# Final residual update and output stores spread over the Vector, Scalar, GpSimd and Sync engines

A Trainium2 kernel in raw Bass, reviewed for correctness before it was run.

## The reference

~~~python
import math
import jax, jax.numpy as jnp
from jax import lax
import numpy as np
D_MODEL = 2048
BATCH = 1
SEQ = 256
DEPTH = 1
HEAD_DIM = 64
SWA_HEADS = 16
SWA_KV_HEADS = 2
SWA_WINDOW = 128
DSA_HEADS = 8
DSA_KV_RANK = 128
IDX_HEADS = 8
IDX_DIM = 64
DSA_TOPK_MAX = 256
QBLOCK = 128
RET_HEADS = 8
RET_CHUNK = 128
A_WIDTH = SWA_HEADS * HEAD_DIM
B_WIDTH = DSA_HEADS * HEAD_DIM
C_WIDTH = RET_HEADS * HEAD_DIM
MIX_WIDTH = A_WIDTH + B_WIDTH + C_WIDTH
MIX_COLS = (
    A_WIDTH, SWA_KV_HEADS * HEAD_DIM, SWA_KV_HEADS * HEAD_DIM,
    B_WIDTH, DSA_KV_RANK, IDX_HEADS * IDX_DIM, IDX_DIM, IDX_HEADS,
    C_WIDTH, C_WIDTH, C_WIDTH, C_WIDTH,
)
MIX_IN_WIDTH = sum(MIX_COLS)
MIX_SPLITS = [int(v) for v in np.cumsum(MIX_COLS)[:-1]]
D_FF = 5504
N_MOD = 9
EPS = 1e-6
kernel_name = "hymba_style_swa_dsa_retention_macaron"
def rms_norm(x, g):
    xf = x.astype(jnp.float32)
    y = xf * lax.rsqrt(jnp.mean(xf * xf, axis=-1, keepdims=True) + EPS)
    return (y * g.astype(jnp.float32)).astype(x.dtype)
def alibi_slopes(n):
    return jnp.asarray(2.0 ** (-8.0 * np.arange(1, n + 1) / n), dtype=jnp.float32)
def swiglu(h, w_in, w_out):
    gate, up = jnp.split(h @ w_in, 2, axis=-1)
    return (jax.nn.silu(gate) * up) @ w_out
def swa_attention(q, k, v, sinks):
    b, s, _, dh = q.shape
    w = SWA_WINDOW
    nb = s // w
    g = SWA_HEADS // SWA_KV_HEADS
    f32 = jnp.float32
    qb = q.reshape(b, nb, w, SWA_KV_HEADS, g, dh)
    def band(t):
        prev = jnp.pad(t, ((0, 0), (w, 0), (0, 0), (0, 0)))[:, :s]
        return jnp.concatenate([prev.reshape(b, nb, w, SWA_KV_HEADS, dh),
                                t.reshape(b, nb, w, SWA_KV_HEADS, dh)], axis=2)
    kb, vb = band(k), band(v)
    i = jnp.arange(w)[:, None]
    j = jnp.arange(2 * w)[None, :]
    dist = i - j + w
    key_pos = jnp.arange(nb)[:, None, None] * w - w + j[None]
    valid = (dist >= 0) & (dist < w) & (key_pos >= 0)
    slopes = alibi_slopes(SWA_HEADS).reshape(SWA_KV_HEADS, g)[:, :, None, None, None]
    scores = jnp.einsum('bnihgd,bnjhd->bhgnij', qb, kb).astype(f32) * dh ** -0.5
    scores = jnp.where(valid, scores - slopes * dist.astype(f32), -jnp.inf)
    sink = sinks.astype(f32).reshape(SWA_KV_HEADS, g)[:, :, None, None, None]
    m = jnp.maximum(scores.max(axis=-1, keepdims=True), sink)
    e = jnp.exp(scores - m)
    p = e / (e.sum(axis=-1, keepdims=True) + jnp.exp(sink - m))
    out = jnp.einsum('bhgnij,bnjhd->bnihgd', p.astype(v.dtype), vb)
    return out.reshape(b, s, SWA_HEADS * dh)
def dsa_attention(q, ckv, iq, ik, iw, w_uk, w_uv):
    b, s, _, dh = q.shape
    f32 = jnp.float32
    topk = min(DSA_TOPK_MAX, s // 4)
    nb = s // QBLOCK
    slopes = alibi_slopes(DSA_HEADS)[None, :, None, None]
    q_lat = jnp.einsum('bshd,rhd->bshr', q, w_uk)
    key_pos = jnp.arange(s)
    def to_blocks(t):
        return jnp.moveaxis(t.reshape((b, nb, QBLOCK) + t.shape[2:]), 1, 0)
    def one_block(args):
        blk, ql, iqb, iwb = args
        t = blk * QBLOCK + jnp.arange(QBLOCK)
        logit = jnp.einsum('bthd,bsd->bths', iqb, ik).astype(f32) * IDX_DIM ** -0.5
        score = jnp.einsum('bth,bths->bts', iwb.astype(f32) * IDX_HEADS ** -0.5, jax.nn.relu(logit))
        score = jnp.where(key_pos[None, None, :] <= t[None, :, None], score, -jnp.inf)
        _, idx = lax.top_k(score, topk)
        c_sel = jax.vmap(lambda cc, ii: cc[ii])(ckv, idx)
        att = jnp.einsum('bthr,btkr->bhtk', ql, c_sel).astype(f32) * dh ** -0.5
        dist = (t[:, None] - idx).astype(f32)
        att = att - slopes * dist[:, None]
        att = jnp.where((idx <= t[:, None])[:, None], att, -jnp.inf)
        p = jax.nn.softmax(att, axis=-1)
        return jnp.einsum('bhtk,btkr->bthr', p.astype(c_sel.dtype), c_sel)
    o = lax.map(one_block, (jnp.arange(nb), to_blocks(q_lat), to_blocks(iq), to_blocks(iw)))
    o = jnp.moveaxis(o, 0, 1).reshape(b, s, DSA_HEADS, DSA_KV_RANK)
    return jnp.einsum('bshr,rhd->bshd', o, w_uv).reshape(b, s, DSA_HEADS * dh)
def retention(q, k, v, gate, norm_g):
    b, s, h, dh = q.shape
    f32 = jnp.float32
    cs = RET_CHUNK
    nc = s // cs
    lg = jnp.log(1.0 - 2.0 ** (-5.0 - jnp.arange(h, dtype=f32)))
    i = jnp.arange(cs, dtype=f32)
    diff = i[:, None] - i[None, :]
    inner_decay = jnp.where(diff >= 0, jnp.exp(lg[:, None, None] * jnp.maximum(diff, 0.0)), 0.0)
    q_decay = jnp.exp(lg[None, :] * (i[:, None] + 1.0))[None, :, :, None]
    k_decay = jnp.exp(lg[None, :] * (cs - 1.0 - i[:, None]))[None, :, :, None]
    chunk_decay = jnp.exp(lg * cs)[None, :, None, None]
    def to_chunks(t):
        return jnp.moveaxis(t.reshape(b, nc, cs, h, dh), 1, 0)
    def step(state, xs):
        qc, kc, vc = (t.astype(f32) for t in xs)
        kc = kc * dh ** -0.5
        inner = jnp.einsum('bihd,bjhd->bhij', qc, kc) * inner_decay
        out = jnp.einsum('bhij,bjhd->bihd', inner, vc)
        out = out + jnp.einsum('bihd,bhde->bihe', qc, state) * q_decay
        state = state * chunk_decay + jnp.einsum('bjhd,bjhe->bhde', kc * k_decay, vc)
        return state, out
    state0 = jnp.zeros((b, h, dh, dh), f32)
    _, o = lax.scan(step, state0, (to_chunks(q), to_chunks(k), to_chunks(v)))
    o = jnp.moveaxis(o, 0, 1).reshape(b, s, h, dh)
    mu = jnp.mean(o, axis=-1, keepdims=True)
    var = jnp.mean(jnp.square(o - mu), axis=-1, keepdims=True)
    o = ((o - mu) * lax.rsqrt(var + EPS)).reshape(b, s, h * dh) * norm_g.astype(f32)
    return (o * jax.nn.silu(gate.astype(f32))).astype(q.dtype)
def token_mixer(h, w_in, w_out, sinks, kv_norm, w_uk, w_uv, ret_norm):
    b, s, _ = h.shape
    aq, ak, av, bq, bkv, biq, bik, biw, cq, ck, cv, cg = jnp.split(h @ w_in, MIX_SPLITS, axis=-1)
    def heads(t, n):
        return t.reshape(b, s, n, HEAD_DIM)
    oa = swa_attention(heads(aq, SWA_HEADS), heads(ak, SWA_KV_HEADS), heads(av, SWA_KV_HEADS), sinks)
    ob = dsa_attention(heads(bq, DSA_HEADS), rms_norm(bkv, kv_norm),
                       biq.reshape(b, s, IDX_HEADS, IDX_DIM), bik, biw, w_uk, w_uv)
    oc = retention(heads(cq, RET_HEADS), heads(ck, RET_HEADS), heads(cv, RET_HEADS), cg, ret_norm)
    return jnp.concatenate([oa, ob, oc], axis=-1) @ w_out
def sandwich(x, fn, g_pre, g_post, shift, scale, gate, res_w):
    h = rms_norm(x, g_pre) * (1.0 + scale[:, None]) + shift[:, None]
    y = rms_norm(fn(h), g_post)
    return x + res_w * gate[:, None] * y
def setup_inputs(seed: int = 0) -> dict:
    key = jax.random.key(seed)
    ks = jax.random.split(key, 17)
    f32 = jnp.float32
    nrm = lambda k, shp, sc: jax.random.normal(k, shp, f32) * sc
    return {
        "x": nrm(ks[0], (BATCH, SEQ, D_MODEL), 1.0),
        "c": nrm(ks[1], (BATCH, D_MODEL), 1.0),
        "ada_w": nrm(ks[2], (DEPTH, D_MODEL, N_MOD * D_MODEL), 0.5 * D_MODEL ** -0.5),
        "ada_b": nrm(ks[3], (DEPTH, N_MOD * D_MODEL), 0.01),
        "norm_g": 1.0 + nrm(ks[4], (DEPTH, 6, D_MODEL), 0.05),
        "ffn1_w_in": nrm(ks[5], (DEPTH, D_MODEL, 2 * D_FF), D_MODEL ** -0.5),
        "ffn1_w_out": nrm(ks[6], (DEPTH, D_FF, D_MODEL), D_FF ** -0.5),
        "ffn2_w_in": nrm(ks[7], (DEPTH, D_MODEL, 2 * D_FF), D_MODEL ** -0.5),
        "ffn2_w_out": nrm(ks[8], (DEPTH, D_FF, D_MODEL), D_FF ** -0.5),
        "mix_w_in": nrm(ks[9], (DEPTH, D_MODEL, MIX_IN_WIDTH), D_MODEL ** -0.5),
        "mix_w_out": nrm(ks[10], (DEPTH, MIX_WIDTH, D_MODEL), MIX_WIDTH ** -0.5),
        "swa_sinks": nrm(ks[11], (DEPTH, SWA_HEADS), 1.0),
        "dsa_kv_norm": 1.0 + nrm(ks[12], (DEPTH, DSA_KV_RANK), 0.05),
        "dsa_w_uk": nrm(ks[13], (DEPTH, DSA_KV_RANK, DSA_HEADS, HEAD_DIM), DSA_KV_RANK ** -0.5),
        "dsa_w_uv": nrm(ks[14], (DEPTH, DSA_KV_RANK, DSA_HEADS, HEAD_DIM), DSA_KV_RANK ** -0.5),
        "ret_norm": 1.0 + nrm(ks[15], (DEPTH, C_WIDTH), 0.05),
    }
def reference(x, c, ada_w, ada_b, norm_g, ffn1_w_in, ffn1_w_out, ffn2_w_in, ffn2_w_out,
              mix_w_in, mix_w_out, swa_sinks, dsa_kv_norm, dsa_w_uk, dsa_w_uv, ret_norm):
    cond = jax.nn.silu(c)
    for l in range(DEPTH):
        mod = cond @ ada_w[l] + ada_b[l]
        sh1, sc1, gt1, sh2, sc2, gt2, sh3, sc3, gt3 = jnp.split(mod, N_MOD, axis=-1)
        x = sandwich(x, lambda h: swiglu(h, ffn1_w_in[l], ffn1_w_out[l]),
                     norm_g[l, 0], norm_g[l, 1], sh1, sc1, gt1, 0.5)
        x = sandwich(x, lambda h: token_mixer(h, mix_w_in[l], mix_w_out[l], swa_sinks[l], dsa_kv_norm[l],
                                              dsa_w_uk[l], dsa_w_uv[l], ret_norm[l]),
                     norm_g[l, 2], norm_g[l, 3], sh2, sc2, gt2, 1.0)
        x = sandwich(x, lambda h: swiglu(h, ffn2_w_in[l], ffn2_w_out[l]),
                     norm_g[l, 4], norm_g[l, 5], sh3, sc3, gt3, 0.5)
    return x
_drawn_inputs = setup_inputs
def setup_inputs(seed=0):
    import zlib
    import numpy as np
    out = dict(_drawn_inputs(seed))
    spreads = {}
    factors = {}
    for name, (base, spread) in spreads.items():
        noise = np.random.default_rng([zlib.crc32(name.encode()), seed]).standard_normal(out[name].shape)
        drawn = base * np.exp(spread * noise) if base else spread * noise
        out[name] = __import__('jax').numpy.asarray(drawn.astype(out[name].dtype))
    for name, factor in factors.items():
        out[name] = (out[name] * factor).astype(out[name].dtype)
    return out
~~~

## The kernel before

This version passed the check below.

Parts that the change does not touch are left out, as marked.

~~~python
from contextlib import ExitStack
import numpy as np
import concourse.bass as bass
from concourse import mybir
ALU = mybir.AluOpType
ACT = mybir.ActivationFunctionType
F32 = mybir.dt.float32
F32R = mybir.dt.float32r
AX_X = mybir.AxisListType.X
P = 128
SEQ, D, DFF = 256, 2048, 5504
TILES = SEQ // P
KD = D // P
NB = 512
HD = 64
A_HEADS, A_KV, B_HEADS, C_HEADS = 16, 2, 8, 8
KV_RANK = 128
EPS = 1e-6
BIG = 1e30
COLS = (A_HEADS * HD, A_KV * HD, A_KV * HD, B_HEADS * HD, KV_RANK, B_HEADS * HD, HD, B_HEADS,
        C_HEADS * HD, C_HEADS * HD, C_HEADS * HD, C_HEADS * HD)
AQ, AK, AV, BQ, BKV, BIQ, BIK, BIW, CQ, CK, CV, CG = [sum(COLS[:i]) for i in range(len(COLS))]
MIX_IN = sum(COLS)
TOPK = min(256, SEQ // 4)
FBLOCKS = -(-DFF // NB)
TAIL = DFF - (FBLOCKS - 1) * NB
LOOP = 8
ROWS_AT = (3, 5, 7, 9)
PARTS = (((BKV, NB),), ((AK, 2 * P), (BIQ + 3 * P, P + HD + B_HEADS)), ((AQ, NB),), ((AQ + NB, NB),), ((BQ, NB),),
         ((CQ, NB),), ((CK, NB),), ((CV, NB),), ((CG, NB),))
PBLOCKS = len(PARTS)
PWIDTH = [sum(w for _, w in part) for part in PARTS]
OUT0 = 8 * PBLOCKS
MIX_UNITS = OUT0 + 32
FFN_GROUPS = 3 * FBLOCKS
G_FFN = (0, FFN_GROUPS + PBLOCKS + 4)
G_IN = FFN_GROUPS
G_OUT = G_IN + PBLOCKS
Y_FFN = (0, 4 * FBLOCKS + 16)
Y_OUT = 4 * FBLOCKS
STRIP_CHUNKS = ((0, 4), (4, 4), (8, 4), (12, 2), (14, 2))
STRIPS = len(STRIP_CHUNKS)
FULL = sum(n == 4 for _, n in STRIP_CHUNKS)
OPENING = 3
STRIP_TILES = [2 * n for _, n in STRIP_CHUNKS]
ADA_PRE = sum(STRIP_TILES)
MODS_PRE = ((0, 1), (1, 2))
MODS_LATER = ((3, 2), (4, 3), (6, 2), (7, 3), (2, 1), (5, 0), (8, 3))
SUMMED = (3, 4, 6, 7)
# ... lines 50 to 69 left out
def build(nc, x_in, c_in, ada_w, ada_b, norm_g, f1_in, f1_out, f2_in, f2_out, m_in, m_out, sinks_in,
          kvn_in, uk_in, uv_in, rn_in, consts, out):
    ctx = ExitStack()
    with ctx:
        def sb(name, shape, dt=F32):
            return ctx.enter_context(nc.sbuf_tensor(name, shape, dt))
        def sem(name):
            return ctx.enter_context(nc.semaphore(name))
# ... lines 78 to 157 left out
        ps_g = ctx.enter_context(nc.psum_tensor("ps_g", [P, 2, NB], F32))
        ps_u = ctx.enter_context(nc.psum_tensor("ps_u", [P, 2, NB], F32))
        ps_t = ctx.enter_context(nc.psum_tensor("ps_t", [P, 2, NB], F32))
        ps_y = ctx.enter_context(nc.psum_tensor("ps_y", [P, 2, NB], F32))
# ... lines 162 to 166 left out
        cond_landed, c_landed, x_landed, const_landed = sem("cond_landed"), sem("c_landed"), sem("x_landed"), sem("const_landed")
        cond_raw, xn_first = sem("cond_raw"), sem("xn_first")
        gpost_landed, tab_landed, out_landed = sem("gpost_landed"), sem("tab_landed"), sem("out_landed")
        decay_landed, uv_done, ro_done_head = sem("decay_landed"), sem("uv_done"), sem("ro_done_head")
        turned_done, sums_ready = sem("turned_done"), sem("sums_ready")
        misc_done, misc_copied, s_used = sem("misc_done"), sem("misc_copied"), sem("s_used")
        o_copied, ckv_ready, iq_ready = sem("o_copied"), sem("ckv_ready"), sem("iq_ready")
        bias_landed = sem("bias_landed")
        ident_landed, small_done = sem("ident_landed"), sem("small_done")
        cond_ready, acc_zero, consts_set = sem("cond_ready"), sem("acc_zero"), sem("consts_set")
        early_hi, early_lo = sem("early_hi"), sem("early_lo")
        hi_done, lo_done, pe_used = sem("hi_done"), sem("lo_done"), sem("pe_used")
        ada_done = sem("ada_done")
        silu_done, h_done = sem("silu_done"), sem("h_done")
        ht_done, ht_hi_done, ht_lo_done = sem("ht_done"), sem("ht_hi_done"), sem("ht_lo_done")
        y_added, y_gated, proj_done = sem("y_added"), sem("y_gated"), sem("proj_done")
        cols_done, modcol_done = sem("cols_done"), sem("modcol_done")
        gate_scaled, gbc_done = sem("gate_scaled"), sem("gbc_done")
        gate_hi_done, gate_lo_done = sem("gate_hi_done"), sem("gate_lo_done")
        ysq_done, xsq_done, var_ready, rstd_ready = sem("ysq_done"), sem("xsq_done"), sem("var_ready"), sem("rstd_ready")
        xt_copied = sem("xt_copied")
        y_first, xn_ready = sem("y_first"), sem("xn_ready")
        pe_half = sem("pe_half")
        x_new = sem("x_new")
        xt_done, xt_hi_done, xt_lo_done = sem("xt_done"), sem("xt_hi_done"), sem("xt_lo_done")
        dve_chain, act_chain = sem("dve_chain"), sem("act_chain")
        kdup_done, ckvsq_done = sem("kdup_done"), sem("ckvsq_done")
        s_done, e_done, p_ready = sem("s_done"), sem("e_done"), sem("p_ready")
        pt_done, pt_copied, pv_done = sem("pt_done"), sem("pt_copied"), sem("pv_done")
        ol_copied, o_hi_done, o_lo_done = sem("ol_copied"), sem("o_hi_done"), sem("o_lo_done")
        r_decayed, ro_copied = sem("r_decayed"), sem("ro_copied")
        cent_ready, csq_done, rvar_ready, rrstd_ready = sem("cent_ready"), sem("csq_done"), sem("rvar_ready"), sem("rrstd_ready")
        cgate_done, oc_ready, oct_done = sem("cgate_done"), sem("oc_ready"), sem("oct_done")
        win_v = [w[0].rearrange("(k p) n -> p k n", p=P) for w in (f1_in, f2_in)]
        wout_v = [w[0].rearrange("(k p) n -> p k n", p=P) for w in (f1_out, f2_out)]
        min_v = m_in[0].rearrange("(k p) n -> p k n", p=P)
        mout_v = m_out[0].rearrange("(k p) n -> p k n", p=P)
        ada_v = ada_w[0].rearrange("(k p) n -> k p n", p=P)
        HEADS = A_HEADS + B_HEADS
        def head_at(h):
            return 29 + 3 * (h // 2) + h % 2 if h < A_HEADS else 53 + 2 * (h - A_HEADS)
        LOGITS_AT, RET_AT, ROUND_AT = 21, 71, 35
        MISC = [("iq", 0, 9), ("iq", 1, 10), ("iq", 2, 11), ("iq", 3, 17), ("k", 0, 18), ("k", 1, 19), ("k", 2, 20), ("ckv", 0, 21)]
        MISC += [("aq", c, 25 + c) for c in range(4)] + [("aq", 4 + c, 33 + c) for c in range(4)]
        MISC += [("uk", c, 38 + c) for c in range(2)] + [("bq", c, 41 + c) for c in range(4)]
        MISC += [("ql", h, 45 + h) for h in range(B_HEADS)]
        MISC += [("cq", c, 53 + c) for c in range(4)] + [("ck", c, 57 + c) for c in range(4)]
        def misc_count(kind, i):
            return [m[:2] for m in MISC].index((kind, i)) + 1
# ... lines 216 to 232 left out
        XT_PRE, XT_PART = 8, 12
        SQ_PART = 6
        EARLY_GROUPS = (G_IN, G_FFN[1])
        EARLY_CHUNK = {G_IN: 12, G_FFN[1]: 8}
# ... lines 237 to 240 left out
        GATE_CHUNK = (4, 0, 4)
# ... lines 242 to 261 left out
        def _(sp):
            def load_group(g, src_of):
                for s in range(4):
                    dst, src = src_of(s)
                    sp.wait_ge(lo_done, 8 * g - 8 + 2 * s + 2 + ((0, 2, 1, 0)[s] if g == G_FFN[0] + OPENING else 0))
                    sp.dma_start(dst, src).then_inc(w_landed[s], 16)
            def in_cols(view, col, width):
                return lambda s: (w_raw[:, s, :, 0:width], view[:, 4 * s:4 * s + 4, bass.ds(col, width)])
            def out_rows(view, chunk, chunks):
                return lambda s: (w_raw[:, s, 0:chunks, :], view[:, bass.ds(chunk, chunks), s * NB:(s + 1) * NB])
            def load_gpost(n):
                sp.dma_start(gpost, norm_g[0, 2 * n + 1:2 * n + 2, :].broadcast_to((P, D))).then_inc(gpost_landed, 16)
            def ffn_loads(f):
                g0, win, wout = G_FFN[f], win_v[f], wout_v[f]
# ... lines 276 to 287 left out
                for i in range(LOOP):
                    if i == LOOP - 1:
                        if f == 0:
                            sp.wait_ge(turned_done, 2 * 3)
                        load_gpost(2 * f)
                    hidden(i + 2, g0 + 5 + 3 * i, NB)
                if f == 0:
                    sp.dma_start(dist_a[:, :], consts[:, 128:512]).then_inc(const_landed, 16)
                    sp.dma_start(dist_b[:, :], consts[:, 512:896]).then_inc(const_landed, 16)
                    sp.dma_start(kvg[:, :], kvn_in[0:1, :].broadcast_to((P, KV_RANK))).then_inc(const_landed, 16)
                    sp.dma_start(sink[:, :], sinks_in[0:1, :].broadcast_to((P, A_HEADS))).then_inc(const_landed, 16)
                hidden(FBLOCKS - 1, g0 + 5 + 3 * LOOP, TAIL)
                load_group(g0 + 8 + 3 * LOOP, out_rows(wout, (FBLOCKS - 1) * 4, TAIL // P))
# ... lines 301 to 339 left out
            def load_parts(g, part):
                for s in range(4):
                    sp.wait_ge(lo_done, 8 * g - 8 + 2 * s + 2)
                    at = 0
                    for col, width in part:
                        sp.dma_start(w_raw[:, s, :, at:at + width], min_v[:, 4 * s:4 * s + 4, col:col + width]).then_inc(w_landed[s], 16)
                        at += width
            for b in range(PBLOCKS):
                load_parts(G_IN + b, PARTS[b])
                if b == 0:
                    sp.wait_ge(gate_scaled, 1)
                    load_gpost(1)
                if b == 2:
                    sp.wait_ge(xt_done, 8 * 2)
                    sp.dma_start(w_uk, uk_in[0].rearrange("r h d -> r (h d)")).then_inc(tab_landed, 16)
                    sp.dma_start(w_uv, uv_in[0].rearrange("r h d -> r (h d)")).then_inc(tab_landed, 16)
            for g in range(4):
                load_group(G_OUT + g, out_rows(mout_v, 4 * g, 4))
                if g == 0:
                    sp.wait_ge(misc_done, misc_count("ck", 3))
                    sp.dma_start(decay.rearrange("p h n -> p (h n)"), consts[:, 896:896 + 2048]).then_inc(decay_landed, 16)
                if g == 1:
                    sp.wait_ge(pv_done, HEADS)
                    sp.dma_start(rnorm, rn_in[0:1, :].broadcast_to((P, NB))).then_inc(tab_landed, 16)
            sp.wait_ge(s_done, s_count("ret", C_HEADS - 1))
            ffn_loads(1)
            for q in range(2 * TILES):
                t, cols = q // 2, slice((q % 2) * D // 2, (q % 2 + 1) * D // 2)
                sp.wait_ge(x_new, 4 * TILES + q + 1)
                sp.dma_start(out[0, t * P:(t + 1) * P, cols], x_sb[:, t, cols]).then_inc(out_landed, 16)
            sp.wait_ge(out_landed, 16 * 2 * TILES)
        @block.gpsimd
        def _(pool):
            nc.gpsimd.memset(ones[:, :], 1.0).then_inc(consts_set, 1)
            nc.gpsimd.memset(neghalf[:, :], -0.5).then_inc(consts_set, 1)
            pool.wait_ge(consts_set, 2)
            count = [0]
            def start_acc(mod, pos):
                nc.gpsimd.memset(acc[:, pos, :], 0.0).then_inc(acc_zero, 1)
                count[0] += 1
                pool.wait_ge(acc_zero, count[0])
                pool.dma_start(acc[0:1, pos, :], ada_b[0:1, mod * D:(mod + 1) * D]).then_inc(bias_landed, 16)
                pool.wait_ge(bias_landed, 16 * count[0])
            powers = [0]
            def power(lo, hi):
                powers[0] += 1
                pool.wait_ge(var_ready, powers[0])
                nc.gpsimd.tensor_tensor(rstd[:, lo:hi], ss[:, lo:hi], neghalf[:, 0:hi - lo], ALU.pow).then_inc(rstd_ready, 1)
            def turn_powers(n):
                for t in range(TILES):
                    power(t, t + 1)
                    if n < 2:
                        power(2 + t, 3 + t)
            power(2, 4)
            def load_ada(a):
                mod, k = MODS_LATER[a // KD][0], a % KD
                pool.wait_ge(ada_done, ADA_PRE + a - 1)
                pool.dma_start(ada_raw[:, a % 2, :], ada_v[k, :, mod * D:(mod + 1) * D]).then_inc(ada_later[a % 2], 16)
            pool.wait_ge(lo_done, 8 * (G_FFN[0] + OPENING) - 8)
            load_ada(0)
            load_ada(1)
            pool.wait_ge(modcol_done, STRIPS)
            start_acc(2, 1)
            start_acc(5, 0)
            for a in range(2, ADA_FFN2):
                load_ada(a)
            turn_powers(0)
            power(4, 6)
            pool.wait_ge(rvar_ready, 1)
            nc.gpsimd.tensor_tensor(rstat[:, 2, :], rstat[:, 1, :], neghalf[:, 0:16], ALU.pow).then_inc(rrstd_ready, 1)
            pool.wait_ge(oct_done, 2)
            start_acc(8, 3)
            turn_powers(1)
            for a in range(ADA_FFN2, ADA_FFN2 + KD):
                load_ada(a)
            turn_powers(2)
        @block.scalar
        def _(act):
            act.dma_start(ident[:, :], consts[:, 0:128]).then_inc(ident_landed, 16)
            act.dma_start(mod_rows[:, :], c_in[0].rearrange("(k p) -> k p", p=P)).then_inc(cond_landed, 16)
            for t in range(TILES):
                act.dma_start(x_sb[:, t, :], x_in[0, t * P:(t + 1) * P, :]).then_inc(x_landed, 16)
            for n in range(3):
                act.dma_start(small_rows[n * KD:(n + 1) * KD, :], norm_g[0, 2 * n].rearrange("(k p) -> k p", p=P)).then_inc(c_landed, 16)
            act.dma_start(small_rows[3 * KD:5 * KD, :], ada_b[0, 0:2 * D].rearrange("(k p) -> k p", p=P)).then_inc(c_landed, 16)
            act.dma_start(small_rows[5 * KD:7 * KD, :], ada_b[0, 3 * D:5 * D].rearrange("(k p) -> k p", p=P)).then_inc(c_landed, 16)
            act.dma_start(more_rows[:, :], ada_b[0, 6 * D:8 * D].rearrange("(k p) -> k p", p=P)).then_inc(c_landed, 16)
            act.wait_ge(cond_raw, 1)
            nc.scalar.activation(cond[:, :], ps_y[:, 1, 0:KD], ACT.Silu).then_inc(cond_ready, 1)
            chain = [0]
            def link(ins):
                chain[0] += 1
                ins.then_inc(act_chain, 1)
                act.wait_ge(act_chain, chain[0])
            def hi_group(g, chunks, width, hooks=None, units=range(8)):
                for u in units:
                    s, hf = divmod(u, 2)
                    if hf == 0:
                        act.wait_ge(w_landed[s], landed(g, s))
                    n = min(2, chunks - 2 * hf)
                    need(act, pe_used, 8 * g + u - (7 if g in EARLY_GROUPS and u in (4, 5) else 3))
                    nc.scalar.activation(w_hi[:, u % 4, 0:n, 0:width],
                                         w_raw[:, s, 2 * hf:2 * hf + n, 0:width],
                                         ACT.Copy).then_inc(hi_done, 3 if g in EARLY_GROUPS and u == 2 else 1)
                    for h in (hooks or {}).get(u, ()):
                        h()
            def early_high(g):
                def f():
                    act.wait_ge(w_landed[0], landed(g, 0))
                    act.wait_ge(pe_used, 8 * g - 8)
                    for u in range(2):
                        nc.scalar.activation(early_weights(g, u)[0], w_raw[:, 0, 2 * u:2 * u + 2, :], ACT.Copy).then_inc(early_hi, 1)
                return f
            def gate_high(n, pos, half):
                def f():
                    gate_free(act, n)
                    act.wait_ge(gate_scaled, n + 1)
                    cols = slice(half * D // 2, (half + 1) * D // 2)
                    nc.scalar.activation(gate_parts(n)[0][:, cols], acc[:, pos, cols], ACT.Copy).then_inc(gate_hi_done, 1)
                return f
            def silu_of(j, g, width):
# ... lines 461 to 465 left out
            def ht_hi(j, chunks, dst=hT_hi, ps=ps_t):
                def f():
                    act.wait_ge(ht_done, j + 1)
                    nc.scalar.activation(dst[:, 0:chunks, :],
                                         ps[:, :, :].rearrange("p b (c n) -> p (b c) n", n=SEQ)[:, 0:chunks, :],
                                         ACT.Copy).then_inc(ht_hi_done, 1)
                return f
            def ffn_act(f):
# ... lines 474 to 499 left out
            def first_x_squares():
                for t in range(TILES):
                    act.wait_ge(x_landed, 16 * TILES)
                    nc.scalar.activation(yacc[:, t, :], x_sb[:, t, :], ACT.Square, accum_out=ss[:, 2 + t:3 + t]).then_inc(xsq_done, 1)
                    act.wait_ge(xsq_done, t + 1)
            def x_square(n, t, hf):
                act.wait_ge(x_new, 4 * (n - 1) + 2 * t + hf + 1)
                part = slice(hf * 1024, (hf + 1) * 1024)
                nc.scalar.activation(yacc[:, t, part], x_sb[:, t, part], ACT.Square, accum_out=ssx[:, t, hf:hf + 1]).then_inc(xsq_done, 1)
            def first_xt_hi(b):
                act.wait_ge(modcol_done, 1 + [chunk + n > 2 * b for chunk, n in STRIP_CHUNKS].index(True))
# ... lines 511 to 514 left out
                link(ins)
                nc.scalar.activation(xT_hi[:, 2 * b:2 * b + 2, :], xT_raw[:, 2 * b:2 * b + 2, :], ACT.Copy).then_inc(xt_hi_done, 1)
            def scaled(n, b, out, src, width):
                for c in range(2):
# ... lines 519 to 522 left out
            def xt_hi_part(n, b, t):
# ... lines 524 to 529 left out
                nc.scalar.activation(xT_hi[:, 2 * b:2 * b + 2, t * P:(t + 1) * P], raw.rearrange("p (c n) -> p c n", n=P),
                                     ACT.Copy).then_inc(xt_hi_done, 1)
            def xt_hi_pair(n, b):
                act.wait_ge(xt_done, 8 * n + b + 1)
                act.wait_ge(xt_lo_done, xt_count(n, 3, 0 if b < 6 else 1))
                scaled(n, b, raw_pair(b), xt_pair_bank(b), SEQ)
                nc.scalar.activation(xT_hi[:, 2 * b:2 * b + 2, :], raw_pair(b).rearrange("p (c n) -> p c n", n=SEQ),
                                     ACT.Copy).then_inc(xt_hi_done, 1)
            def turn(n, y0, g, width):
                sq = SQ_PART * n
                for b in range(2):
                    act.wait_ge(y_added, y0 + b + 1)
                    y_square(n, b, 0, 2 * b)
                    y_square(n, b, 1, 2 * b + 1).then_inc(ysq_done, 1)
                act.wait_ge(ysq_done, sq + 2)
                for b in (2, 3):
                    act.wait_ge(y_first, 2 * n + b - 1)
                    y_square(n, b, 0, b - 2).then_inc(ysq_done, 1)
                if g is not None:
                    x_square(n + 1, 0, 0)
                    x_square(n + 1, 0, 1)
                for b in (2, 3):
                    act.wait_ge(y_added, y0 + b + 1)
                    y_square(n, b, 1, b).then_inc(ysq_done, 1)
                if g is None:
                    return
                hi_group(g, 4, width, None, range(2, 4))
                xt_hi_part(n + 1, 0, 0)
                xt_hi_part(n + 1, 1, 0)
                x_square(n + 1, 1, 0)
                xt_hi_part(n + 1, 2, 0)
                x_square(n + 1, 1, 1)
                xt_hi_part(n + 1, 3, 0)
                for b in range(4):
                    xt_hi_part(n + 1, b, 1)
                for b in range(4, 8):
                    hi_group(g, 4, width, None, range(b, b + 1))
                    xt_hi_pair(n + 1, b)
            act.wait_ge(consts_set, 2)
            nc.scalar.activation(ones_r[:, :], ones[:, :], ACT.Copy)
            first_x_squares()
            act.wait_ge(small_done, 1)
            nc.scalar.activation(gpre[:, :, :], ps_y[:, 0, 0:3 * KD].rearrange("p (n k) -> p n k", k=KD), ACT.Copy)
            nc.scalar.activation(bias1[:, :, :], ps_y[:, 0, 3 * KD:9 * KD].rearrange("p (n k) -> p n k", k=KD), ACT.Copy).then_inc(cond_ready, 1)
            act.wait_ge(rstd_ready, 1)
            for t in range(TILES):
                nc.scalar.activation(yacc[:, t, :], x_sb[:, t, :], ACT.Copy, scale=rstd[:, 2 + t:3 + t]).then_inc(xn_first, 1)
            for b in range(8):
                act.wait_ge(xt_done, b + 1 if b < 4 else 8)
                nc.scalar.activation(xT_raw[:, 2 * b:2 * b + 2, :], banks[b].rearrange("p (c n) -> p c n", n=SEQ), ACT.Copy).then_inc(xt_copied, 1)
            act.wait_ge(xt_copied, 8)
            def first_hi(v):
# ... lines 582 to 586 left out
                need(act, pe_used, v - 3)
                nc.scalar.activation(w_hi[:, v % 4, :, :], w_raw[:, q % 4, 2 * hf:2 * hf + 2, :], ACT.Copy).then_inc(hi_done, 1)
            for s in range(STRIPS):
                start, units = first_units(s)
# ... lines 591 to 604 left out
            def proj_out(b):
# ... lines 606 to 623 left out
                if b == 7:
                    act.wait_ge(s_done, s_count("head", A_HEADS - 1))
                    nc.scalar.activation(cv, ps[:, :, :], ACT.Copy).then_inc(proj_done, 1)
                elif b == 8:
                    nc.scalar.activation(cgate, ps[:, :, :], ACT.Silu).then_inc(proj_done, 1)
                else:
                    nc.scalar.activation(stage[:, b % 2, :, 0:PWIDTH[b]], ps[:, :, 0:PWIDTH[b]], ACT.Copy).then_inc(proj_done, 1)
            def latent_squares():
                act.wait_ge(proj_done, 1)
# ... lines 633 to 635 left out
            def misc_copy(kind, i):
# ... lines 637 to 648 left out
                else:
                    dst = {"iq": iqT, "aq": qT_a, "bq": qT_b, "cq": cqT, "ck": ckT}[kind][:, i, :]
                nc.scalar.activation(dst, src, ACT.Copy).then_inc(misc_copied, 1)
            def head_exp(h):
                st = stat[:, h % 2, :]
# ... lines 654 to 661 left out
            def weights_copy(h):
                act.wait_ge(pt_done, h + 1)
                need(act, pv_done, h - 1)
                nc.scalar.activation(pT[:, h % 2, :], ps_y[:, 0, 0:3 * P], ACT.Copy).then_inc(pt_copied, 1)
            def pair_copy(q):
                if q == 0:
# ... lines 668 to 672 left out
                else:
# ... lines 674 to 676 left out
                    src = ps_y[:, 1, SEQ:2 * SEQ]
                nc.scalar.activation(o_raw[:, q % 8, :], src, ACT.Copy).then_inc(o_copied, 1)
            def latent_copy(h):
                act.wait_ge(pv_done, A_HEADS + h + 1)
                need(act, uv_done, h)
                nc.scalar.activation(olatT, ps_y[:, 1, 0:SEQ], ACT.Copy).then_inc(ol_copied, 1)
            def split_hi(q):
                act.wait_ge(o_copied, 2 * q + 2)
                if q >= 2:
                    act.wait_ge(pe_used, 8 * G_OUT)
                dst = hT_hi[:, 2 * q:2 * q + 2, :] if q < 2 else xT_hi[:, 2 * q:2 * q + 2, :]
                nc.scalar.activation(dst, o_raw[:, 2 * q % 8:2 * q % 8 + 2, :], ACT.Copy).then_inc(o_hi_done, 1)
            def retention_copy(half):
                act.wait_ge(ro_done_head, 4 * half + 4)
                nc.scalar.activation(ro[:, :, half * SEQ:(half + 1) * SEQ], ps_y[:, half, :].rearrange("p (t n) -> p t n", t=TILES),
                                     ACT.Copy).then_inc(ro_copied, 1)
            def centred_squares():
                act.wait_ge(cent_ready, 1)
                nc.scalar.activation(csq, cent, ACT.Square).then_inc(csq_done, 1)
            def retention_hi(b):
                act.wait_ge(oct_done, b + 1)
                nc.scalar.activation(xT_hi[:, 12 + 2 * b:14 + 2 * b, :], ps_t[:, b, :].rearrange("p (c n) -> p c n", n=SEQ),
                                     ACT.Copy).then_inc(o_hi_done, 1)
            for u in range(8, MIX_UNITS):
                b = u // 8
# ... lines 702 to 739 left out
        def _(dve):
# ... lines 741 to 757 left out
            def early_low(g):
                def f():
                    for u in range(2):
                        dve.wait_ge(early_hi, 2 * EARLY_GROUPS.index(g) + u + 1)
                        hi, lo = early_weights(g, u)
                        nc.vector.tensor_tensor(lo, w_raw[:, 0, 2 * u:2 * u + 2, :], hi.bitcast(F32), ALU.subtract).then_inc(early_lo, 1)
                return f
            def ada_unit(a):
# ... lines 766 to 783 left out
            def y_add(g, idx, n, fresh=False, pairs=(ps_y, ps_t)):
                def f():
# ... lines 786 to 788 left out
                    if fresh:
                        nc.vector.tensor_copy(cols, pairs[n % 2][:, :, :]).then_inc(y_added, 1)
                    else:
                        nc.vector.tensor_tensor(cols, pairs[n % 2][:, :, :], cols, ALU.add).then_inc(y_added, 1)
                return f
            def h_mul(j, g, width, used=None):
# ... lines 795 to 800 left out
                return f
            def ht_lo(j, chunks, hi=hT_hi, lo=hT_lo, ps=ps_t):
                def f():
                    dve.wait_ge(ht_hi_done, j + 1)
                    nc.vector.tensor_tensor(lo[:, 0:chunks, :],
                                            ps[:, :, :].rearrange("p b (c n) -> p (b c) n", n=SEQ)[:, 0:chunks, :],
                                            hi[:, 0:chunks, :].bitcast(F32), ALU.subtract).then_inc(ht_lo_done, 1)
                return f
            def column_sums(i, half):
# ... lines 810 to 830 left out
            def gate_low(n, pos, half):
                def f():
                    dve.wait_ge(gate_hi_done, 2 * n + half + 1)
                    hi, lo = gate_parts(n)
                    cols = slice(half * D // 2, (half + 1) * D // 2)
                    nc.vector.tensor_tensor(lo[:, cols], acc[:, pos, cols], hi[:, cols].bitcast(F32), ALU.subtract).then_inc(gate_lo_done, 1)
                return f
            def ffn_dve(f):
# ... lines 839 to 878 left out
            def turn(n, rows, g, y0, gn, width, pairs=(ps_y, ps_t)):
                sq, p = SQ_PART * n, n + 1
                def gated(b, t=None):
                    dve.wait_ge(ysq_done, sq + (b + 1 if t is None else 2 * t + b + 1))
                    cols = slice(b * NB, (b + 1) * NB)
                    gate = rows[b // 2][:, b % 2, :]
# ... lines 885 to 889 left out
                    else:
                        ins = nc.vector.tensor_tensor(yacc[:, t, cols], yacc[:, t, cols], gate, ALU.mult)
                    ins.then_inc(y_gated, 1)
                def last_add(b, t):
                    dve.wait_ge(y_added, y0 + (2 if t == 0 else b))
# ... lines 895 to 899 left out
                    nc.vector.tensor_tensor(yacc[:, t, cols], pairs[b % 2][:, t, :], yacc[:, t, cols],
                                            ALU.add).then_inc(y_added if t else y_first, 1)
                def variance(col, parts):
                    link(nc.vector.reduce_sum(ss[:, col:col + 1], parts, AX_X))
                    nc.vector.tensor_scalar(ss[:, col:col + 1], ss[:, col:col + 1], 1.0 / D, EPS, ALU.mult, ALU.add).then_inc(var_ready, 1)
                    norms[0] += 1
                    return norms[0]
                def x_update(t, hf, ready):
                    cols = slice(hf * D // 2, (hf + 1) * D // 2)
                    dve.wait_ge(rstd_ready, ready)
                    dve.wait_ge(y_gated, sq + 4 + 2 * t)
                    nc.vector.scalar_tensor_tensor(x_sb[:, t, cols], yacc[:, t, cols], rstd[:, t:t + 1], x_sb[:, t, cols],
                                                   ALU.mult, ALU.add).then_inc(x_new, 1)
                def x_normal(t, hf, ready):
                    cols = slice(hf * D // 2, (hf + 1) * D // 2)
                    dve.wait_ge(rstd_ready, ready)
                    dve.wait_ge(x_new, 4 * n + 2 * t + 2)
                    nc.vector.tensor_scalar(yacc[:, t, cols], x_sb[:, t, cols], rstd[:, 2 + t:3 + t], None, ALU.mult).then_inc(xn_ready, 1)
                def xt_rest(b, t=None):
                    dve.wait_ge(xt_hi_done, xt_count(p, b, t))
                    if t is None:
                        lo, hi, raw = xT_lo[:, 2 * b:2 * b + 2, :], xT_hi[:, 2 * b:2 * b + 2, :], raw_pair(b).rearrange("p (c n) -> p c n", n=SEQ)
                    else:
                        rows = slice(t * P, (t + 1) * P)
                        lo, hi, raw = xT_lo[:, 2 * b:2 * b + 2, rows], xT_hi[:, 2 * b:2 * b + 2, rows], raw_part(b, t).rearrange("p (c n) -> p c n", n=P)
                    nc.vector.tensor_tensor(lo, raw, hi.bitcast(F32), ALU.subtract).then_inc(xt_lo_done, 1)
                gated(0)
                last_add(2, 0)
                gated(1)
                last_add(3, 0)
                gated(2, 0)
                if gn is None:
                    last_add(2, 1)
                dve.wait_ge(ysq_done, sq + 4)
                y_first_ready = variance(0, ssy[:, 0:1, :])
                gated(3, 0)
                if gn is None:
                    last_add(3, 1)
                    x_update(0, 0, y_first_ready)
                    gated(2, 1)
                    dve.wait_ge(ysq_done, sq + 6)
                    y_second_ready = variance(1, ssy[:, 1:2, :])
                    gated(3, 1)
                    x_update(0, 1, y_first_ready)
                    x_update(1, 0, y_second_ready)
                    x_update(1, 1, y_second_ready)
                    return
                x_update(0, 0, y_first_ready)
                x_update(0, 1, y_first_ready)
                last_add(2, 1)
                last_add(3, 1)
                dve.wait_ge(xsq_done, 2 + 4 * n + 2)
                x_first_ready = variance(2, ssx[:, 0:1, :])
                gated(2, 1)
                x_normal(0, 0, x_first_ready)
                dve.wait_ge(ysq_done, sq + 6)
                y_second_ready = variance(1, ssy[:, 1:2, :])
                gated(3, 1)
                x_update(1, 0, y_second_ready)
                x_update(1, 1, y_second_ready)
                xt_rest(0, 0)
                xt_rest(1, 0)
                lo_group(gn, 4, width, None, range(2, 3))
                lo_group(gn, 4, width, None, range(3, 4))
                xt_rest(2, 0)
                dve.wait_ge(xsq_done, 2 + 4 * n + 4)
                x_second_ready = variance(3, ssx[:, 1:2, :])
                x_normal(1, 0, x_second_ready)
                xt_rest(3, 0)
                x_normal(0, 1, x_first_ready)
# ... lines 970 to 1002 left out
            def first_columns(s):
# ... lines 1004 to 1008 left out
                nc.vector.scalar_tensor_tensor(modcol[:, 0, 0, cols], bias1[:, 1, cols], 1.0, gpre[:, 0, cols],
                                               ALU.add, ALU.mult).then_inc(modcol_done, 1)
            def first_xt_lo(b):
                dve.wait_ge(xt_hi_done, b + 1)
# ... lines 1013 to 1017 left out
            dve.wait_ge(xsq_done, 2)
            nc.vector.tensor_scalar(ss[:, 2:4], ss[:, 2:4], 1.0 / D, EPS, ALU.mult, ALU.add).then_inc(var_ready, 1)
            norms[0] += 1
            for i in range(2, STRIP_TILES[0]):
# ... lines 1022 to 1072 left out
            def latent_variance():
                dve.wait_ge(ckvsq_done, 2)
                nc.vector.tensor_scalar(ss[:, 4:6], ss[:, 4:6], 1.0 / KV_RANK, EPS, ALU.mult, ALU.add).then_inc(var_ready, 1)
                norms[0] += 1
            def latents():
                dve.wait_ge(rstd_ready, norms[0])
                for t in range(TILES):
                    last = nc.vector.scalar_tensor_tensor(ckv[:, t, :], stage[:, 0, t, 0:KV_RANK], rstd[:, 4 + t:5 + t],
# ... lines 1081 to 1126 left out
            def split_lo(q):
                dve.wait_ge(o_hi_done, q + 1)
                hi, lo = (hT_hi, hT_lo) if q < 2 else (xT_hi, xT_lo)
                nc.vector.tensor_tensor(lo[:, 2 * q:2 * q + 2, :], o_raw[:, 2 * q % 8:2 * q % 8 + 2, :],
                                        hi[:, 2 * q:2 * q + 2, :].bitcast(F32), ALU.subtract).then_inc(o_lo_done, 1)
            def retention_decay(h):
                if h == 0:
# ... lines 1134 to 1148 left out
            def retention_variance():
                dve.wait_ge(csq_done, 1)
                link(nc.vector.reduce_sum(rstat[:, 1, :], csq.rearrange("p t (h d) -> p (t h) d", d=HD), AX_X))
                nc.vector.tensor_scalar(rstat[:, 1, :], rstat[:, 1, :], 1.0 / HD, EPS, ALU.mult, ALU.add).then_inc(rvar_ready, 1)
            def retention_scale():
                dve.wait_ge(rrstd_ready, 1)
# ... lines 1155 to 1224 left out
        def _(pe):
# ... lines 1226 to 1328 left out
            def first_group(n, g, width, ps, ps_warm):
                pe.wait_ge(y_gated, SQ_PART * (n - 1) + 2)
                warm(16, ps_warm)
                pe.wait_ge(xsq_done, 2 + 4 * (n - 1) + 1)
# ... lines 1333 to 1618 left out
_INS = ["x", "c", "ada_w", "ada_b", "norm_g", "ffn1_w_in", "ffn1_w_out", "ffn2_w_in", "ffn2_w_out", "mix_w_in", "mix_w_out",
# ... lines 1620 to 1631 left out
def kernel(**inputs):
# ... lines 1633 to 1638 left out
    for name, a in given.items():
        arrays[f"in_{name}"] = a
        args.append(nc.dram_tensor(f"in_{name}", a.shape, mybir.dt.from_np(a.dtype), kind="ExternalInput").ap())
    args.append(nc.dram_tensor("out", (1, SEQ, D), F32, kind="ExternalOutput").ap())
# ... lines 1643 to 1646 left out
~~~

## The change

The closing turn of the second feed-forward block has a serial tail on the Vector engine, and the change shortens it. The right half of token tile 0 leaves the Vector engine: the Scalar engine scales the gated rows by `rstd[:, 0:1]` in place, and GpSimd then adds them to `x_sb`. The Vector engine gates tile 1 earlier and writes its right half as two quarters, so that the stores can start sooner. Five output stores, four from the Sync queue and one from the Scalar queue, replace the four equal ones.

~~~diff
--- before.py
+++ after.py
@@ -187,8 +187,9 @@
         xt_copied = sem("xt_copied")
         y_first, xn_ready = sem("y_first"), sem("xn_ready")
         pe_half = sem("pe_half")
         x_new = sem("x_new")
+        y_scaled, x_pool = sem("y_scaled"), sem("x_pool")
         xt_done, xt_hi_done, xt_lo_done = sem("xt_done"), sem("xt_hi_done"), sem("xt_lo_done")
         dve_chain, act_chain = sem("dve_chain"), sem("act_chain")
         kdup_done, ckvsq_done = sem("kdup_done"), sem("ckvsq_done")
         s_done, e_done, p_ready = sem("s_done"), sem("e_done"), sem("p_ready")
@@ -362,13 +363,15 @@
                     sp.wait_ge(pv_done, HEADS)
                     sp.dma_start(rnorm, rn_in[0:1, :].broadcast_to((P, NB))).then_inc(tab_landed, 16)
             sp.wait_ge(s_done, s_count("ret", C_HEADS - 1))
             ffn_loads(1)
-            for q in range(2 * TILES):
-                t, cols = q // 2, slice((q % 2) * D // 2, (q % 2 + 1) * D // 2)
+            for q, (t, lo, hi) in enumerate(((0, 0, 2), (1, 0, 2), (1, 2, 3))):
+                cols = slice(lo * NB, hi * NB)
                 sp.wait_ge(x_new, 4 * TILES + q + 1)
                 sp.dma_start(out[0, t * P:(t + 1) * P, cols], x_sb[:, t, cols]).then_inc(out_landed, 16)
-            sp.wait_ge(out_landed, 16 * 2 * TILES)
+            sp.wait_ge(x_pool, 1)
+            sp.dma_start(out[0, 0:P, D // 2:D], x_sb[:, 0, D // 2:D]).then_inc(out_landed, 16)
+            sp.wait_ge(out_landed, 16 * 5)
         @block.gpsimd
         def _(pool):
             nc.gpsimd.memset(ones[:, :], 1.0).then_inc(consts_set, 1)
             nc.gpsimd.memset(neghalf[:, :], -0.5).then_inc(consts_set, 1)
@@ -412,8 +415,10 @@
             turn_powers(1)
             for a in range(ADA_FFN2, ADA_FFN2 + KD):
                 load_ada(a)
             turn_powers(2)
+            pool.wait_ge(y_scaled, 1)
+            nc.gpsimd.tensor_tensor(x_sb[:, 0, D // 2:D], yacc[:, 0, D // 2:D], x_sb[:, 0, D // 2:D], ALU.add).then_inc(x_pool, 1)
         @block.scalar
         def _(act):
             act.dma_start(ident[:, :], consts[:, 0:128]).then_inc(ident_landed, 16)
             act.dma_start(mod_rows[:, :], c_in[0].rearrange("(k p) -> k p", p=P)).then_inc(cond_landed, 16)
@@ -551,8 +556,13 @@
                 for b in (2, 3):
                     act.wait_ge(y_added, y0 + b + 1)
                     y_square(n, b, 1, b).then_inc(ysq_done, 1)
                 if g is None:
+                    act.wait_ge(y_gated, sq + 4)
+                    act.wait_ge(rstd_ready, 10)
+                    nc.scalar.activation(yacc[:, 0, D // 2:D], yacc[:, 0, D // 2:D], ACT.Copy, scale=rstd[:, 0:1]).then_inc(y_scaled, 1)
+                    act.wait_ge(x_new, 4 * TILES + 4)
+                    act.dma_start(out[0, P:2 * P, 3 * NB:4 * NB], x_sb[:, 1, 3 * NB:4 * NB]).then_inc(out_landed, 16)
                     return
                 hi_group(g, 4, width, None, range(2, 4))
                 xt_hi_part(n + 1, 0, 0)
                 xt_hi_part(n + 1, 1, 0)
@@ -933,17 +943,19 @@
                 dve.wait_ge(ysq_done, sq + 4)
                 y_first_ready = variance(0, ssy[:, 0:1, :])
                 gated(3, 0)
                 if gn is None:
+                    gated(2, 1)
                     last_add(3, 1)
                     x_update(0, 0, y_first_ready)
-                    gated(2, 1)
                     dve.wait_ge(ysq_done, sq + 6)
                     y_second_ready = variance(1, ssy[:, 1:2, :])
                     gated(3, 1)
-                    x_update(0, 1, y_first_ready)
                     x_update(1, 0, y_second_ready)
-                    x_update(1, 1, y_second_ready)
+                    for quarter in (2, 3):
+                        cols = slice(quarter * NB, (quarter + 1) * NB)
+                        nc.vector.scalar_tensor_tensor(x_sb[:, 1, cols], yacc[:, 1, cols], rstd[:, 1:2], x_sb[:, 1, cols],
+                                                       ALU.mult, ALU.add).then_inc(x_new, 1)
                     return
                 x_update(0, 0, y_first_ready)
                 x_update(0, 1, y_first_ready)
                 last_add(2, 1)
~~~

## The check

The check is the build for the chip, then a run in the instruction-level simulator with its race detector on. The run must end, and the outputs must be finite and agree with the reference within bounds. The ways it can end:

A. it passes
B. a data race: two accesses to the same memory (SBUF, PSUM or DRAM) that nothing orders, a PSUM bank conflict among them
C. a semaphore race: a wait that different increments can meet, or an increment or clear that is not ordered with a wait and can change what the wait sees
D. deadlock or hang: instructions wait on each other for ever, whether the build finds the cycle, the simulator stops, or the run times out
E. NaN or inf turns up in an output or on the way
F. wrong values: finite, but they differ from the reference by more than the check allows
G. a read of memory that was never written or still holds another tile's data, or an access out of bounds
H. the build refuses the kernel: no space, an operand or instruction that the hardware rules do not allow, or a check of the builder such as low-precision accumulation
I. the chip stops the program with an error

## The review, before the run

**Least trusted place: `act.wait_ge(rstd_ready, 10)` before the new scaling activation.** The activation reads `rstd[:, 0:1]`, which GpSimd writes in `power(0, 1)` of `turn_powers(2)`. Only GpSimd is seen to increment `rstd_ready`, once per `power` call, and its whole block is visible:

- `power(2, 4)`: 1
- `turn_powers(0)`, four calls since `n < 2`: 2 to 5
- `power(4, 6)` for the latents: 6
- `turn_powers(1)`, four calls: 7 to 10
- `turn_powers(2)`, two calls: 11 for column 0, 12 for column 1

The Vector side agrees. `norms[0]` is 1 after the first norm, 5 after turn 0, 6 after `latent_variance` and 10 after turn 1. `y_first_ready` in the last turn is therefore 11. `rvar_ready` and `rrstd_ready` are separate and do not enter this count.

So 10 is the last power of turn 1, which wrote `rstd[:, 3:4]`. The wait is already met when this turn begins, and it does not cover the write that the activation needs.

**Can another edge order the two?**

- `act.wait_ge(y_gated, sq + 4)` is 16, met by `gated(3, 0)`. The Vector engine issues that after `variance(0, ...)` raises `var_ready`, but without waiting for GpSimd's answer.
- The preceding `act.wait_ge(y_added, y0 + b + 1)` for b = 3 is met by `last_add(3, 1)`. After the change it follows `gated(2, 1)` and precedes `x_update(0, 0, ...)`.
- That `x_update` is the first Vector instruction of this turn seen to wait for `rstd_ready` 11. Scalar waits on a later Vector result, `x_new` 12, only after the activation.

The reverse order is not enforced either, because GpSimd's write needs only `var_ready` 11. The GpSimd write and Scalar read of `rstd[:, 0:1]` are therefore unordered. The Trainium skill, in "Trainium Architecture — The Big Picture", says engines run in parallel and synchronise only through semaphores.

In time the power probably lands first: two gates, an add and a square lie between. The numbers might well come out right, but a race detector asks for the edge. An early read would take turn 1's scale and give finite wrong values. Waiting for 11 would close it.

**Checked and found safe**

- `x_new`: turns 0 and 1 give 8. This turn gives 9 for tile 0 left, 10 for tile 1 left, 11 and 12 for the quarters. Sync waits 9, 10, 11 with matching slices; Scalar waits 12 for columns 1536 to 2047.
- `out_landed`: three loop stores, one after `x_pool`, one from Scalar make five. `16 * 5` is the full total, so mixed queues do no harm. The five slices cover the output once.
- `y_gated`: the fourth increment is still `gated(3, 0)`, since `gated(2, 1)` moved only behind it. `x_update(1, 0)` waits for 18, the sixth; both quarters follow it on the same engine.
- Moving `gated(2, 1)` before `last_add(3, 1)`: it needs `ysq_done` 17, whose square needs `y_added` y0 + 3 from `last_add(2, 1)`, already issued. There is no cycle.
- `yacc[:, 0, D // 2:D]`: gated by Vector, scaled by Scalar after `y_gated` 16, read by GpSimd after `y_scaled`. `x_update(0, 0)` touches only the left half.
- `x_sb[:, 0, D // 2:D]`: earlier Vector accesses precede `gated(3, 0)`, so GpSimd inherits their order through `y_scaled`. The store waits for `x_pool`.
- Operands: GpSimd reads and writes SBUF only, all float32. A `Copy` activation with an `rstd` column as scale was already used for the first norm.
- Numerics: multiply then add replaces the fused form, with at most rounding differences.

Chances: A 7%, B 84%, C 2%, D 1%, E 1%, F 3%, G 1%, H 1%, I 0%.

Forecast: B.

## The result

The version failed with a data race.

~~~text
RaceCondition: Single-core race (core 0)
READ(rstd) without proper synchronization with prior op WRITE(rstd) which is Pool instruction #137, but this READ is only synchronized with Pool instructions through #120.
Prior Instruction I-1075 :  PL TensorTensor wait:S[var_ready]>=11 out=[dt.float32@rstd_set:[[8, 128], [1, 1]]] in=[dt.float32@ss_set:[[8, 128], [1, 1]], dt.float32@neghalf_set:[[16, 128], [1, 1]]] op=AluOpType.pow  update:S[rstd_ready]++1
Current Instruction I-3443 : ACT Activation wait:S[rstd_ready]>=10 out=[dt.float32@arena_set+9216:[[15248, 128], [1, 1024]]] in=[dt.float32@arena_set+9216:[[15248, 128], [1, 1024]], 0, dt.float32@rstd_set:[[8, 128], [1, 1]], 0] func=ActivationFunctionType.Copy  update:S[y_scaled]++1
~~~

## The repair

A later version passed the same check. Against the failing version:

~~~diff
--- before.py
+++ after.py
@@ -552,19 +552,19 @@
                     y_square(n, b, 0, b - 2).then_inc(ysq_done, 1)
                 if g is not None:
                     x_square(n + 1, 0, 0)
                     x_square(n + 1, 0, 1)
                 for b in (2, 3):
                     act.wait_ge(y_added, y0 + b + 1)
                     y_square(n, b, 1, b).then_inc(ysq_done, 1)
                 if g is None:
                     act.wait_ge(y_gated, sq + 4)
-                    act.wait_ge(rstd_ready, 10)
+                    act.wait_ge(rstd_ready, 1 + 4 + 1 + 4 + 1)
                     nc.scalar.activation(yacc[:, 0, D // 2:D], yacc[:, 0, D // 2:D], ACT.Copy, scale=rstd[:, 0:1]).then_inc(y_scaled, 1)
                     act.wait_ge(x_new, 4 * TILES + 4)
                     act.dma_start(out[0, P:2 * P, 3 * NB:4 * NB], x_sb[:, 1, 3 * NB:4 * NB]).then_inc(out_landed, 16)
                     return
                 hi_group(g, 4, width, None, range(2, 4))
                 xt_hi_part(n + 1, 0, 0)
                 xt_hi_part(n + 1, 1, 0)
                 x_square(n + 1, 1, 0)
                 xt_hi_part(n + 1, 2, 0)
~~~

## Why

The fault is the line `act.wait_ge(rstd_ready, 10)`, placed before the Scalar activation that takes `scale=rstd[:, 0:1]`. The threshold is one too low for the write that the activation needs.

**The count.** `rstd_ready` rises by one for each `power` call on GpSimd:

- `power(2, 4)` brings it to 1.
- `turn_powers(0)` makes four calls, because `n < 2` adds a second call per tile, and brings it to 5.
- `power(4, 6)` brings it to 6.
- `turn_powers(1)` makes four more calls, `power(0, 1)`, `power(2, 3)`, `power(1, 2)` and `power(3, 4)`, and brings it to 10.
- `turn_powers(2)` makes two calls: `power(0, 1)` is the eleventh and `power(1, 2)` the twelfth.

The tenth increment comes from `power(3, 4)` of turn 1. The scale for tile 0 in the last turn comes from the eleventh. The wait is therefore met by increments of earlier turns and orders nothing in this one.

**The tool message.** The prior write is the GpSimd `pow` with `wait:S[var_ready]>=11`. Each `power` waits for `var_ready` at its own ordinal, so this is the eleventh call. It is Pool instruction #137, and the read is synchronized only through #120.

The gap fits the code if waits take no number of their own, which the log suggests by printing them as fields. The tenth power is then #120, the 16 transfers of `for a in range(ADA_FFN2, ADA_FFN2 + KD)` are #121 to #136, and the eleventh power is #137.

**No other edge helps.**

- `act.wait_ge(y_gated, sq + 4)` needs 12 + 4 = 16, which `gated(3, 0)` reaches.
- The wait on `y_added` for b = 3 is met by `last_add(3, 1)`.
- The Vector engine issues both after `variance(0, ssy[:, 0:1, :])`, which raises `var_ready`. Neither waits for GpSimd's answer.
- `x_update(0, 0, y_first_ready)` does wait for 11, but it follows `last_add(3, 1)`. Scalar waits on a result later than that only after the activation.

**The repair.** Its only line is `act.wait_ge(rstd_ready, 1 + 4 + 1 + 4 + 1)`, which is 11. The terms are the first norm, turn 0, the latents, turn 1 and the first power of the last turn. One engine raises this semaphore, so 11 implies that the eleventh power has completed.

This is a cure and not a silenced check: the producer now precedes the reader. It adds no cycle. The eleventh power's own wait is for `var_ready` 11, which the Vector engine raises after squares that Scalar has already issued. The later version passed. The reordered gates, the quarter stores, `x_pool` and the five-store count are unchanged and had no part in the fault.

**Not settled.** The log does not say what value the activation read in the failing run, or how far apart the two instructions ran. The log ends at this race and shows no comparison of outputs.

## On a chip

Yes, in principle: the engines run in parallel and only semaphores order them, as the Trainium skill's "Trainium Architecture — The Big Picture" states, and nothing here orders the GpSimd write before the Scalar read. An early read would scale the right half of tile 0 by turn 1's factor and give finite wrong values. The Vector work between `variance(0, ...)` and the activation probably lets the power land first, but no chip run is shown.

## The review in hindsight

The review named the right line and the right letter. The deciding step was writing out every increment of `rstd_ready` across the whole GpSimd block, "7 to 10" for turn 1 and "11 for column 0" for turn 2. It checked that against the Vector engine's `norms[0]`, which gives `y_first_ready` as 11. The tool's `var_ready>=11` on the unordered write confirms the 11, and the step from #120 to #137 fits the 10.

It then tested whether `y_gated` or `y_added` could carry the missing edge, and found that both come from Vector instructions that do not wait for GpSimd. That closed the one way the low count could have been harmless. Its proposed fix, waiting for 11, is the repair that passed. It also allowed that the values might come out right, and kept that possibility apart from the ordering question.

## What to carry to other kernels

When work moves to another engine, see that the new reader is ordered after every operand's producer, by its own wait or through an engine that had waited for that producer, including small ones such as a `[P, 1]` scale. Where a running semaphore serves several phases, write out the increments phase by phase, and check that the threshold names the increment of the write that is read and not the last one of the phase before. A wait that earlier phases have already met orders nothing of the present phase. A wait on a third engine helps only if that engine had waited for the producer, directly or through others, before the instruction that raises the semaphore.
